# A change to a kernel

A Trainium2 kernel in raw Bass. Each change is traced through the code before it is run; then its result is given, and at the end why.

## The inputs

From the reference program:

~~~python
D_MODEL = 1024
BATCH = 1
SEQ = 256
DEPTH = 2
ATTN_WIDTH = D_MODEL // 2
RNN_WIDTH = D_MODEL - ATTN_WIDTH
DIFF_HEAD_DIM = 64
N_DIFF_HEADS = ATTN_WIDTH // (2 * DIFF_HEAD_DIM)
V_HEAD_DIM = 2 * DIFF_HEAD_DIM
ROT_DIM = DIFF_HEAD_DIM // 4
ROPE_THETA = 500000.0
LRU_BLOCK = 64
N_LRU_BLOCKS = RNN_WIDTH // LRU_BLOCK
CONV_WIDTH = 4
LRU_C = 8.0
D_FF = 4 * D_MODEL
PLE_DIM = 256
Q_BLOCK = 128
EPS = 1e-6
IN_WIDTH = 3 * ATTN_WIDTH + 2 * RNN_WIDTH
DEPTH_2 = 4
N_MIXERS = 3
N_A = (DEPTH_2 + 2) // 3
N_B = (DEPTH_2 + 1) // 3
N_C = DEPTH_2 // 3
N_HEADS = 16
HEAD_DIM = D_MODEL // N_HEADS
D_FF_2 = ((8 * D_MODEL // 3 + 127) // 128) * 128
ROT_DIM_2 = HEAD_DIM // 4
NEG = -1e30
MOBA_BLOCK = 256
MOBA_TOPK = 3
MOBA_Q_CHUNK = 32
MLA_Q_RANK = 384
MLA_KV_RANK = 256
MLA_NOPE = 64
MLA_ROPE = 32
MLA_V = 64
MLA_IN = MLA_Q_RANK + MLA_KV_RANK + MLA_ROPE
_drawn_inputs = setup_inputs
def setup_inputs(seed=0):
    out = dict(first_inputs(seed))
    for name, value in second_inputs(seed + 1).items():
        if name != "x":
            out[name + "_2"] = value
    return out
def setup_inputs(seed=0):
    import zlib
    import numpy as np
    out = dict(_drawn_inputs(seed))
    spreads = {}
    factors = {'lam_q': 3.231,
     'b_gate_a': 8.0,
     'b_gate_x': 8.0,
     'g_ple': 6.744,
     'norm_ffn1_2': 4.065,
     'norm_ffn2_2': 4.866,
     'mla_q_norm_2': 8.0,
     'mla_kv_norm_2': 8.0,
     'final_norm_2': 2.783}
    for name, (base, spread) in spreads.items():
        noise = np.random.default_rng([zlib.crc32(name.encode()), seed]).standard_normal(out[name].shape)
        drawn = base * np.exp(spread * noise) if base else spread * noise
        out[name] = __import__('jax').numpy.asarray(drawn.astype(out[name].dtype))
    for name, factor in factors.items():
        out[name] = (out[name] * factor).astype(out[name].dtype)
    return out
~~~

## The kernel

This version passes the check below. Parts that the changes do not touch are left out, as marked.

~~~python
import math
from contextlib import ExitStack
import numpy as np
import concourse.bass as bass
from concourse import mybir
P = 128
SEQ, D = 256, 1024
TT = SEQ // P
KT = D // P
CH = 2048
RAW, SPLIT = 6, 3
HALF = CH // 2
DEPTH_A, DEPTH_B = 2, 4
D_FF_A = 4 * D
D_FF_B = ((8 * D // 3 + 127) // 128) * 128
PAIRS_A = D_FF_A // SEQ
PAIRS_B = D_FF_B // SEQ
HEADS, HD = 16, 64
# ... lines 19 to 22 left out
EPS = 1e-6
# ... lines 24 to 34 left out
N_NORMS = 3 * DEPTH_A + 1 + 3 * DEPTH_B + 1
# ... lines 36 to 48 left out
    def sig(self, name, key, by=1):
        sem = self.sem(name)
        self.count[name] += by
        assert (name, key) not in self.marks, (name, key)
        self.marks[name, key] = self.count[name]
        return sem, by
    def when(self, name, key):
        return self.sem(name), 1 if self.known is None else self.known[name, key]
def phases():
# ... lines 58 to 67 left out
    out.append(("end", 0, c, n))
    return out
def write(nc, known, stream, x, pT, positions, gains, gains_T, lam_qk, lru_cols, gates, consts, out):
# ... lines 71 to 74 left out
    with ctx:
# ... lines 76 to 78 left out
        sig, when = S.sig, S.when
# ... lines 80 to 82 left out
        h = sb("h", [P, TT, D])
        xn = sb("xn", [P, TT, D])
# ... lines 85 to 87 left out
        gain = sb("gain", [P, D])
        gain_T = sb("gain_T", [P, N_NORMS + 1, KT])
# ... lines 90 to 119 left out
        a_bd = xn[:, 0, :].rearrange("p (m f) -> p m f", m=8)
# ... lines 121 to 123 left out
        b_q, b_k, b_v = cut(0, KT, SEQ), cut(2048, KT, SEQ), cut(4096, TT, D)
        s_l, s_w = [[cut(6144 + 1536 * i + 768 * j, 2, CAUSAL) for j in range(2)] for i in range(2)]
        m_q, m_k, m_v = cut(0, HEADS, SEQ), cut(4096, HEADS, SEQ), cut(8192, TT, D)
        p_in = cut(4096, 2, SEQ)
        partner = [gain[:, 512 * j:512 * j + 512] for j in range(2)]
        m_pT = [cut(6144 + 2 * CAUSAL * i, 2, CAUSAL) for i in range(2)]
        flat_xn = xn[:, :, :].rearrange("p a b -> p (a b)")
# ... lines 131 to 146 left out
        def split_hi(act, c, j=0, i=0):
# ... lines 148 to 153 left out
            act.activation(w_hi[:, k % SPLIT, :], raw[:, k % RAW, :], ACT.Copy).then_inc(hi_done, 1)
# ... lines 155 to 161 left out
        QUARTERS = [slice(0, HALF // 2), slice(HALF // 2, HALF), slice(HALF, CH)]
        def part_hi(act, j):
            act.wait_ge(*(when("half_in", 0) if j < 2 else (raw_full[0], 16)))
            p = QUARTERS[j]
            act.activation(w_hi[:, 0, p], raw[:, 0, p], ACT.Copy).then_inc(*(sig("part_hi", j) if j < 2 else (hi_done, 1)))
# ... lines 167 to 229 left out
        def wide(w, s, kt, n):
            return w[:, s, kt * D + n * 512:kt * D + n * 512 + 512]
# ... lines 232 to 236 left out
        WARM, warm = 10, xn[:, 0, 0:P]
# ... lines 238 to 249 left out
        def flip_lower(pe, n):
# ... lines 251 to 254 left out
            return before_last if n + 1 != N_NORMS - 1 else None
# ... lines 256 to 264 left out
        def x_high(act, n, b):
            act.wait_ge(*when("transposed", (n, b)))
            for kt in (2 * b, 2 * b + 1):
                last = act.activation(xT[:, kt, 0, :], tb[:, b, (kt % 2) * SEQ:(kt % 2 + 1) * SEQ], ACT.Copy,
                                      scale=gain_T[:, n, kt:kt + 1])
# ... lines 270 to 273 left out
        def factor_act(act, n, kind):
            for t in range(TT):
                h_ready(act, n, t, 0)
                h_ready(act, n, t, 1)
                to = xn[:, t, :] if n != BRIDGE + 1 else cut(4096 + D * t, D)
                act.activation(to, h[:, t, :], ACT.Square, accum_out=ss[:, t:t + 1]).then_inc(*sig("sumsq", (n, t)))
            if n == BRIDGE + 1:
                for t in range(TT):
                    act.wait_ge(*when("gained", t))
                    act.activation(cut(4096 + D * (2 + t), D), xn[:, t, :], ACT.Square,
                                   accum_out=ss2[:, t:t + 1]).then_inc(*sig("sumsq", (BRIDGE, t)))
                act.wait_ge(*when("meansq", BRIDGE))
                act.activation(rms, ms, ACT.Sqrt).then_inc(*sig("root", BRIDGE))
            if kind != "mlp":
                root_act(act, n)
        def root_act(act, n):
            act.wait_ge(*when("meansq", n))
            act.activation(rms, ms, ACT.Sqrt).then_inc(*sig("root", n))
        def spread_act(act, n, kind):
            if kind not in ("mlp", "ple", "end"):
                act.wait_ge(*when("spread", n))
                act.activation(rb, acc[:, 3, 0:SEQ] if kind == "ffn" else tb[:, 3, 0:SEQ], ACT.Copy).then_inc(*sig("rb", n))
        def spread(pe, n, to=tb[:, 3, 0:SEQ]):
            pe.wait_ge(*when("diag", n))
            pe.matmul(to, every, diag, start=True, stop=True).then_inc(*sig("spread", n))
        def newton(dve, root, mean, a, b, out_, key):
            dve.wait_ge(*when("root", key))
            dve.reciprocal(a, root).then_inc(*sig("own", (key, "rc")))
            dve.wait_ge(*when("own", (key, "rc")))
            dve.tensor_tensor(b, a, a, ALU.mult).then_inc(*sig("own", (key, "sq")))
            dve.wait_ge(*when("own", (key, "sq")))
            dve.tensor_tensor(b, b, mean, ALU.mult).then_inc(*sig("own", (key, "xm")))
            dve.wait_ge(*when("own", (key, "xm")))
            dve.tensor_scalar(b, b, -0.5, 1.5, ALU.mult, ALU.add).then_inc(*sig("own", (key, "nt")))
            dve.wait_ge(*when("own", (key, "nt")))
            dve.tensor_tensor(out_, b, a, ALU.mult).then_inc(*sig("own", (key, "rstd")))
            dve.wait_ge(*when("own", (key, "rstd")))
# ... lines 311 to 319 left out
        def factor_dve(dve, n, kind):
            if n == BRIDGE + 1:
                for t in range(TT):
                    dve.wait_ge(*when("sumsq", (n, t)))
                dve.tensor_scalar(ms, ss, 1.0 / D, EPS, ALU.mult, ALU.add).then_inc(*sig("meansq", BRIDGE))
                newton(dve, rms, ms, r0, r1, first_rstd, BRIDGE)
                dve.tensor_tensor(r2, first_rstd, first_rstd, ALU.mult).then_inc(*sig("own", "bridge0"))
# ... lines 327 to 329 left out
                dve.tensor_tensor(ss2, ss2, r2, ALU.mult).then_inc(*sig("own", "bridge1"))
                dve.wait_ge(*when("own", "bridge1"))
                dve.tensor_scalar(ms, ss2, 1.0 / D, EPS, ALU.mult, ALU.add).then_inc(*sig("meansq", n))
                newton(dve, rms, ms, r0, r1, rstd, n)
                dve.tensor_tensor(rstd, rstd, first_rstd, ALU.mult).then_inc(*sig("own", "bridge2"))
                dve.wait_ge(*when("own", "bridge2"))
            else:
                for t in range(TT):
                    dve.wait_ge(*when("sumsq", (n, t)))
                dve.tensor_scalar(ms, ss, 1.0 / D, EPS, ALU.mult, ALU.add).then_inc(*sig("meansq", n))
                newton(dve, rms, ms, r0, r1, rstd, n)
            if kind == "mlp":
                dve.tensor_tensor(row_scale, rstd, rstd, ALU.mult).then_inc(*sig("own", (n, "scale")))
                dve.wait_ge(*when("own", (n, "scale")))
            if kind == "ffn":
                dve.tensor_scalar(row_scale, rstd, 0.5, None, ALU.mult).then_inc(*sig("own", (n, "scale")))
                dve.wait_ge(*when("own", (n, "scale")))
            if kind == "ple":
                dve.nop().then_inc(*sig("rstd", n))
# ... lines 349 to 376 left out
        def residual(dve, n, c_last, scale=None):
            for nn in range(2):
                for t in range(TT):
                    if (t, nn) == (1, 1):
                        if n + 1 != N_NORMS - 1:
# ... lines 382 to 386 left out
                    dve.scalar_tensor_tensor(hv, acc[:, 2 * t + nn, :], 1.0 if scale is None else scale[:, t:t + 1], hv,
                                             ALU.mult, ALU.add).then_inc(*sig("h_new", (n + 1, t, nn)))
# ... lines 389 to 427 left out
        def up_part(k, pair, part):
            p = slice(part * SEQ, (part + 1) * SEQ)
# ... lines 430 to 445 left out
        def mlp_act(act, l, c, n):
            base = HT[("mlp", l)]
            def low(k, j, i=0):
# ... lines 449 to 451 left out
                act.activation(two(f_bu), up_part(k or None, 0, 1), ACT.Copy).then_inc(hid_b, 1)
            def hidden(k, i=0):
                act.wait_ge(hid_t, base + 1 + k + 3 * i)
                act.activation(hid[:, k % 3, :, 0, :], two(f_hid), ACT.Copy).then_inc(hid_hi, 1)
# ... lines 456 to 465 left out
        def mlp_dve(dve, l, c, n):
            base, bb = HT[("mlp", l)], BB[("mlp", l)]
            def hidden(k, j, i=0):
                used(dve, c + j, i)
                dve.wait_ge(hid_b, bb + 1 + k + 3 * i)
                dve.tensor_tensor(two(f_up), up_part(k or None, 0, 0), two(f_bu), ALU.add).then_inc(hid_v, 1)
# ... lines 472 to 510 left out
        def ffn_act(act, f, c, n):
            base, bg = HT[("ffn", f)], BG[("ffn", f)]
            def low_gate(k, j, i=0):
# ... lines 514 to 516 left out
                act.activation(two(f_bg), up_part(k or None, 0, 1), ACT.Copy).then_inc(hid_b, 1)
# ... lines 518 to 520 left out
            def low_up(k, j, i=0):
# ... lines 522 to 524 left out
                act.activation(two(f_bu), up_part(k, 1, 1), ACT.Copy).then_inc(hid_b, 1)
            def hidden(k, i=0):
                act.wait_ge(hid_t, base + 1 + k + 2 * i)
                act.activation(hid[:, k % 2, :, 0, :], two(f_hid), ACT.Copy).then_inc(hid_hi, 1)
# ... lines 529 to 545 left out
        def ffn_dve(dve, f, c, n):
            base, bg, bb = HT[("ffn", f)], BG[("ffn", f)], BB[("ffn", f)]
            def gate_sum(k, j, i=0):
                used(dve, c + j, i)
                dve.wait_ge(hid_b, bb + 1 + 2 * k + 4 * i)
                dve.tensor_tensor(two(f_sum), up_part(k or None, 0, 0), two(f_bg), ALU.add).then_inc(hid_p, 1)
# ... lines 552 to 556 left out
            def up_sum(k, j, i=0):
                used(dve, c + j, i)
                dve.wait_ge(hid_b, bb + 2 + 2 * k + 4 * i)
                dve.tensor_tensor(two(f_up), up_part(k, 1, 0), two(f_bu), ALU.add).then_inc(hid_v, 1)
# ... lines 561 to 577 left out
            if n == BRIDGE + 1:
                for t in range(TT):
                    dve.tensor_scalar(h[:, t, :], xn[:, t, :], first_rstd[:, t:t + 1], None, ALU.mult)
            def turn(i):
                for j in range(2):
                    gate_sum(j + 1, 2 + 3 * j, i)
                    gate(j + 1, i)
                    split_lo(dve, c, 2 + 3 * j + SPLIT, i)
                    up_sum(j + 1, 3 + 3 * j, i)
                    hidden(j + 1, i)
                    split_lo(dve, c, 3 + 3 * j + SPLIT, i)
                    hidden_lo(j + 1, i)
                    if j == 0 or not (isinstance(i, int) and i == LAST_TURN):
                        split_lo(dve, c, 4 + 3 * j + SPLIT, i)
            LAST_TURN = (PAIRS_B - 1) // 2 - 1
            repeat(dve, LAST_TURN + 1, True, turn)
            if f < 2 * DEPTH_B - 1:
                residual(dve, n, c + CHUNKS_FFN - 1, row_scale)
            else:
                end_dve(dve, n, c + CHUNKS_FFN - 1)
# ... lines 598 to 604 stand in the diff
                else:
                    dve.wait_ge(*when("acc_done", (c_last, t, nn)))
# ... lines 607 to 631 stand in the diff
            def square(t, nn):
                h_ready(act, END, t, nn)
                part = slice(nn * 512, (nn + 1) * 512)
                return act.activation(cut(D * t + 512 * nn, 512), h[:, t, part], ACT.Square,
                                      accum_out=e_ss[:, 2 * t + nn:2 * t + nn + 1])
            def root(t):
# ... lines 638 to 662 stand in the diff
            if kind in ("mlp", "ffn"):
                HT[kind, l], BG[kind, l], BB[kind, l] = at
                at[0] += PAIRS_A if kind == "mlp" else PAIRS_B
                at[1] += 0 if kind == "mlp" else PAIRS_B
                at[2] += PAIRS_A if kind == "mlp" else 2 * PAIRS_B
        def ple_pe(pe, l, c, n):
            for j in range(4):
                pe.wait_ge(*when("x_lo", (n, j)))
                rows(pe, c + j, acc_tn, lambda kt: xT[:, 2 * j + kt, :, :], 2, 2, j == 0, j == 3,
                     view=wide, acc_done=("gate", c) if j == 3 else None,
                     before_last=(lambda: flip(pe, n, 1, 1)) if j == 0 else None)
            pe.wait_ge(*when("p_lo", l))
            rows(pe, c + 4, lambda t, nn: tb[:, 2 * nn + t, :], lambda kt: cat[:, 6 + kt, :, :], 2, 2, True, True, view=wide,
                 acc_done=c + 4, before_last=flip_lower(pe, n))
        def ple_act(act, l, c, n):
            act.wait_ge(*when("p_in", l))
            act.activation(cat[:, 6:8, 0, :], p_in, ACT.Copy).then_inc(*sig("p_hi", l))
            for j in range(3):
                split_hi(act, c, j + SPLIT)
            act.preload_act_table_set("sigmoid_and_others")
            act.wait_ge(*when("rstd", n))
            for nn in range(2):
                for t in range(TT):
# ... lines 686 to 689 left out
                    act.activation(xn[:, t, nn * 512:(nn + 1) * 512], acc[:, 2 * t + nn, :], ACT.Sigmoid,
                                   scale=rstd[:, t:t + 1]).then_inc(*sig("gate", (l, t, nn)))
            split_hi(act, c, 3 + SPLIT)
        def ple_dve(dve, l, c, n):
# ... lines 694 to 697 left out
            for nn in range(2):
                for t in range(TT):
# ... lines 700 to 705 left out
                    g, hv = xn[:, t, nn * 512:(nn + 1) * 512], h[:, t, nn * 512:(nn + 1) * 512]
                    dve.tensor_tensor(g, tb[:, 2 * nn + t, :], g, ALU.mult).then_inc(*sig("own", ("ple", l, t, nn)))
                    dve.wait_ge(*when("own", ("ple", l, t, nn)))
                    dve.tensor_tensor(hv, hv, g, ALU.add).then_inc(*sig("h_new", (following(n), t, nn)))
# ... lines 710 to 724 left out
        def cat_hi(act, i, g):
            act.wait_ge(*when("head_out", (i, 2 * g + 1)))
            act.activation(cat[:, 2 * g:2 * g + 2, 0, :], two(acc[:, head_bank(g), :]), ACT.Copy).then_inc(*sig("cat_hi", (i, g)))
# ... lines 728 to 760 left out
        def out_dve(dve, n, c):
            def add(t, nn):
                hv = h[:, t, nn * 512:(nn + 1) * 512]
                dve.tensor_tensor(hv, acc_tn(t, nn), hv, ALU.add).then_inc(*sig("h_new", (n + 1, t, nn)))
            dve.wait_ge(*when("acc_done", (c, 0, 0)))
            add(0, 0)
            used(dve, c + 1)
            add(1, 0)
            split_lo(dve, c, 1 + SPLIT)
            dve.wait_ge(*when("acc_done", (c, 0, 1)))
            add(0, 1)
            x_low(dve, n + 1, 0)
            used(dve, c + 3)
            add(1, 1)
# ... lines 775 to 802 left out
        class Feed:
# ... lines 804 to 864 left out
            def some(self, p, part):
                self.run(self.steps[p][part])
        def shift(act, dst, bank, done):
            for a in range(0, P, HD):
                for to, of in ((a, a + HD // 2), (a + HD // 2, a)):
                    last = act.activation(dst[to:to + HD // 2, :], bank[of:of + HD // 2, :], ACT.Copy)
# ... lines 871 to 883 left out
            dve.tensor_tensor(ropeA[:, 1, :], rb, cst[:, C_SINM:C_SINM + SEQ], ALU.mult).then_inc(*sig("own", ("tables", "b", i)))
            dve.wait_ge(*when("own", ("tables", "b", i)))
        def turn_dve(dve, i, c, e):
# ... lines 887 to 890 left out
            dve.tensor_tensor(r, r, sin, ALU.mult).then_inc(*sig("own", ("turn", i, e)))
            dve.wait_ge(*when("own", ("turn", i, e)))
            dve.tensor_tensor(b, b, r, ALU.add).then_inc(*sig("turned", (i, e)))
        def v_take(act, i, c, e):
            used(act, c + e)
            g = e // 3
            for t in range(TT):
                last = act.activation(b_v[:, t, g * SEQ:(g + 1) * SEQ], fed_bank(e)[:, t * SEQ:(t + 1) * SEQ], ACT.Copy,
                                      scale=rstd[:, t:t + 1])
# ... lines 900 to 985 left out
        def softmax_act(act, i, scale, p_T, joined, behind, behind_cat=None):
            for p in range(N_PAIRS + 1):
                if p >= 1:
# ... lines 989 to 992 left out
                    if joined:
                        last = act.activation(p_T(m, None), tb[:, 2:4, 0:CAUSAL], ACT.Copy)
                    else:
                        for u in range(2):
                            last = act.activation(p_T(m, u), tb[:, 2 + u, 0:CAUSAL], ACT.Copy)
                    last.then_inc(*sig("flip_out", (i, m)))
                if p < N_PAIRS:
                    act.wait_ge(*when("top", (i, p)))
                    for u in range(2):
                        hd, dst = 2 * p + u, probs[:, 2 * (p % 2) + u, :]
                        act.activation(dst[:, 0:P], tb[:, u, 0:P], ACT.Exp, bias=nmx[:, hd, 0:1], scale=scale,
                                       accum_out=sm[:, hd, 0:1])
                        last = act.activation(dst[:, P:CAUSAL], tb[:, u, P:CAUSAL], ACT.Exp, bias=nmx[:, hd, 1:2],
                                              scale=scale, accum_out=sm[:, hd, 1:2])
                    last.then_inc(*sig("exps", (i, p)))
                for part in range(3):
                    behind(p, part)
# ... lines 1010 to 1013 left out
        def softmax_dve(dve, i, scale, behind, weights_first=()):
            for p in range(N_PAIRS + 1):
                if p < N_PAIRS:
                    pair = slice(2 * p, 2 * p + 2)
                    dve.wait_ge(*when("scores", (i, p)))
                    dve.tensor_reduce(mx[:, pair, 0], tb[:, 0:2, 0:P], AX.X, ALU.max)
                    dve.tensor_reduce(mx[:, pair, 1], tb[:, 0:2, P:CAUSAL], AX.X, ALU.max).then_inc(*sig("own", ("mx", i, p)))
                    dve.wait_ge(*when("own", ("mx", i, p)))
                    dve.tensor_scalar(nmx[:, pair, :], mx[:, pair, :], -scale, None, ALU.mult).then_inc(*sig("top", (i, p)))
                if p not in weights_first:
                    behind(p, 0)
                if p < N_PAIRS:
                    dve.wait_ge(*when("exps", (i, p)))
                    dve.reciprocal(rs[:, pair, :], sm[:, pair, :]).then_inc(*sig("own", ("rs", i, p)))
# ... lines 1028 to 1050 left out
        def moba_act(act, i, c, n):
            qkv_act(act, "moba", i, c, n)
            steps = PLAN["moba"][1]
            softmax_act(act, i, HD ** -0.5, moba_p_T, True,
                        lambda p, part: feed_act(act, "moba", i, c, c + FED, steps[p][part]))
            out_act(act, c + FED)
        def moba_dve(dve, i, c, n):
            qkv_dve(dve, "moba", i, c, n)
            steps = PLAN["moba"][1]
            def behind(p, part):
                if (p, part) == (6, 1):
                    split_lo(dve, c, FED - 1 + SPLIT)
                feed_dve(dve, "moba", i, c, c + FED, n, steps[p][part])
# ... lines 1064 to 1111 left out
        def stick_act(act, i, c, n):
            qkv_act(act, "stick", i, c, n)
            steps = PLAN["stick"][1]
            def behind(p, part):
                feed_act(act, "stick", i, c, c + FED, steps[p][part])
            act.preload_act_table_set("natural_log_exp_and_others")
            for p in range(N_PAIRS + 1):
                if p < N_PAIRS:
# ... lines 1120 to 1125 left out
                    act.activation(e, e, ACT.Exp, scale=-1.0).then_inc(*sig("own_act", ("e", i, p)))
# ... lines 1127 to 1135 left out
                if p < N_PAIRS:
                    act.wait_ge(*when("keeps", (i, p)))
                    act.activation(keep_hi[:, :, :], s_l[p % 2], ACT.Copy).then_inc(*sig("keeps_hi", (i, p)))
# ... lines 1139 to 1143 left out
        def stick_dve(dve, i, c, n):
            qkv_dve(dve, "stick", i, c, n)
            steps = PLAN["stick"][1]
            def behind(p, part):
                feed_dve(dve, "stick", i, c, c + FED, n, steps[p][part])
            own_keys = strict.unsqueeze(1).unsqueeze(1).to_broadcast([P, 2, 2, P])
            for p in range(N_PAIRS + 1):
                if p < N_PAIRS:
# ... lines 1152 to 1155 left out
                    dve.scalar_tensor_tensor(L, z_banks(p), 0.0, e, ALU.max, ALU.add).then_inc(*sig("own", ("l", i, p)))
# ... lines 1157 to 1189 left out
        LAT_UNITS = [u for u in LAT_FIRST + [u for step in LAT_STEPS for part in step for u in part] if u[0] != "block"]
# ... lines 1191 to 1206 left out
        class LatFeed(Feed):
# ... lines 1208 to 1224 left out
            def some(self, p, part):
                self.run(LAT_STEPS[p][part])
# ... lines 1227 to 1245 left out
            def k(self, unit, g, b):
# ... lines 1247 to 1251 left out
                for f in range(2):
                    o = lat_bank(unit)[:, f * SEQ:(f + 1) * SEQ]
                    for kt in range(2):
                        a = kt * D + (2 * b + f) * P
# ... lines 1256 to 1260 left out
            def v(self, unit, g, t):
                pe, k = self.pe, self.c + UP_KV[g]
                s, o = k % SPLIT, lat_bank(unit)
                for kt in range(2):
                    a_hi, a_lo = kv_T[:, kt, 0, t * P:(t + 1) * P], kv_T[:, kt, 1, t * P:(t + 1) * P]
                    at_ = kt * D + 512
# ... lines 1267 to 1274 left out
        def lat_act(act, i, c, units):
            for unit in units:
                if unit[0] == "q" and unit[1] in (2, 5):
                    split_hi(act, c, UP_Q[Q_ENDS[unit[1]]] + SPLIT)
                if unit[0] == "k":
# ... lines 1280 to 1282 left out
                    for u in range(2):
                        last = act.activation(m_k[0:HD, at_ + u:at_ + u + 3:2, :], two(lat_bank(unit)[HD * u:HD * u + HD, :]), ACT.Copy)
                    last.then_inc(*sig("k_taken", (i, g, b)))
                if unit[0] == "v":
# ... lines 1287 to 1293 left out
                    act.activation(m_v[:, t, g * 512:(g + 1) * 512], lat_bank(unit), ACT.Copy).then_inc(*sig("v_out", (i, g, t)))
# ... lines 1295 to 1355 left out
        def mla_act(act, i, c, n):
            def root(k):
                act.wait_ge(*when("lat_ms", (i, k)))
                act.activation(s8[2][:, 2 * k:2 * k + 2], s8[1][:, 2 * k:2 * k + 2], ACT.Sqrt).then_inc(*sig("root", ("mla", i, k)))
            def q_hi(j, src):
                act.activation(q_T[:, j, 0, :], src, ACT.Copy, scale=gain_T[:, N_NORMS, 2 + j:3 + j])
# ... lines 1362 to 1365 left out
            root(0)
            act.wait_ge(*when("lat_spread", (i, 0)))
            act.activation(kv_rb, tb[:, 2, 0:SEQ], ACT.Copy).then_inc(*sig("kv_rb", i))
# ... lines 1369 to 1372 left out
            for j in range(2):
                act.activation(kv_T[:, j, 0, :], kv_s[:, j * SEQ:(j + 1) * SEQ], ACT.Copy,
                               scale=gain_T[:, N_NORMS, j:j + 1]).then_inc(*sig("kv_hi", (i, j)))
# ... lines 1376 to 1381 left out
            root(1)
# ... lines 1383 to 1385 left out
            softmax_act(act, i, MLA_HD ** -0.5, lambda m, u: l_pT[u], False,
                        lambda p, part: lat_act(act, i, c, LAT_STEPS[p][part]),
                        lambda p: lat_behind_cat(act, c, p))
            out_act(act, c + W_O)
        def mla_dve(dve, i, c, n):
            rstd2 = s8[0][:, 0:2]
            def stats(k):
                two_ = slice(2 * k, 2 * k + 2)
                raw_ss, rk = s8[0][:, 2 + 2 * k:4 + 2 * k], s8[1][:, 4 + 2 * k:6 + 2 * k]
                dve.wait_ge(*when("lat_ss", (i, k)))
                dve.tensor_tensor(raw_ss, tb[:, k, 0:2], rstd2, ALU.mult).then_inc(*sig("own", ("lat_ss", i, k)))
                dve.wait_ge(*when("own", ("lat_ss", i, k)))
                dve.tensor_scalar(s8[1][:, two_], raw_ss, -1.0 / LAT_W[k], EPS, ALU.mult, ALU.add).then_inc(*sig("lat_ms", (i, k)))
                newton(dve, s8[2][:, two_], s8[1][:, two_], s8[3][:, two_], s8[4][:, two_], s8[5][:, two_], ("mla", i, k))
                dve.tensor_tensor(rk, s8[5][:, two_], rstd, ALU.mult).then_inc(*sig("own", ("lat_rk", i, k)))
# ... lines 1401 to 1404 left out
            def q_lo(j, src):
                dve.wait_ge(*when("lat_sq", (i, 2 if j else 1)))
                return dve.scalar_tensor_tensor(q_T[:, j, 1, :], src, gain_T[:, N_NORMS, 2 + j:3 + j], q_T[:, j, 0, :],
                                                ALU.mult, ALU.subtract)
            dve.tensor_tensor(rstd2, rstd, rstd, ALU.mult).then_inc(*sig("own", ("rstd2", i)))
# ... lines 1410 to 1421 left out
            for j in range(2):
                dve.wait_ge(*when("kv_hi", (i, j)))
                dve.scalar_tensor_tensor(kv_T[:, j, 1, :], kv_s[:, j * SEQ:(j + 1) * SEQ], gain_T[:, N_NORMS, j:j + 1],
# ... lines 1425 to 1438 left out
            def behind(p, part):
                if (p, part) in ((5, 0), (7, 0)):
                    split_lo(dve, c, (UP_Q[2] if p == 5 else W_O) + SPLIT)
                if part == 1:
# ... lines 1443 to 1566 left out
        def mix_a_act(act, l, c, n):
            par = lru_par[:, l, :]
            def raw_copy(j):
                used(act, c + j)
                act.activation(a_dst(j), two(A_BANK[j]), ACT.Copy).then_inc(*sig("a_raw", (l, j)))
            def exps(hd):
# ... lines 1573 to 1575 left out
                for u in range(2):
                    m, dst = 2 * hd + u, probs[:, 2 * (hd % 2) + u, :]
                    act.activation(dst[:, 0:P], tb[:, u, 0:P], ACT.Exp, bias=nmx[:, m, 0:1], scale=HD ** -0.5,
                                   accum_out=sm[:, m, 0:1])
                    last = act.activation(dst[:, P:CAUSAL], tb[:, u, P:CAUSAL], ACT.Exp, bias=nmx[:, m, 1:2],
                                          scale=HD ** -0.5, accum_out=sm[:, m, 1:2])
                last.then_inc(*sig("exps", ("a", l, hd)))
            def flip_copy(hd):
# ... lines 1584 to 1586 left out
                act.activation(att_T[:, 0:CAUSAL], tb[:, 2, 0:CAUSAL], ACT.Copy).then_inc(*sig("flip_out", ("a", l, hd)))
            def values(j):
                used(act, c + j)
                g = j - V0
                for t in range(TT):
                    last = act.activation(a_v[:, t, g * SEQ:(g + 1) * SEQ], A_BANK[j][:, t * SEQ:(t + 1) * SEQ], ACT.Copy,
                                          scale=rstd[:, t:t + 1])
# ... lines 1594 to 1600 left out
            def root(g):
                act.wait_ge(*when("o_ms", (l, g)))
                act.activation(s8[1][:, 4 * g:4 * g + 4], s8[0][:, 4 * g:4 * g + 4], ACT.Sqrt)\
                   .then_inc(*sig("root", ("a", l, g)))
            def cat_high(g):
                act.wait_ge(*when("o_T", (l, g)))
                act.activation(cat[:, 2 * g:2 * g + 2, 0, :], two(tb[:, g, :]), ACT.Copy, scale=par[:, L_SUB:L_END])\
# ... lines 1608 to 1629 left out
            for t in range(4):
                act.activation(a_a[:, t, :], a_r[:, t, :], ACT.Exp, scale=sp8n[:, 4 * l + t:4 * l + t + 1])
                last = act.activation(a_th[:, t, :], a_r[:, t, :], ACT.Tanh, scale=sp8[:, 4 * l + t:4 * l + t + 1])
# ... lines 1633 to 1652 left out
            for g in range(2):
                act.wait_ge(*when("lru_y", (l, g)))
                act.activation(cat[:, 4 + 2 * g:6 + 2 * g, 0, :], a_gr[:, 2 * g:2 * g + 2, :], ACT.Copy).then_inc(*sig("y_hi", (l, g)))
# ... lines 1656 to 1661 left out
            root(0)
# ... lines 1663 to 1667 left out
            root(1)
# ... lines 1669 to 1671 left out
        def mix_a_dve(dve, l, c, n):
# ... lines 1673 to 1676 left out
            def turn(j):
# ... lines 1678 to 1683 left out
                dve.tensor_tensor(b, b, bank, ALU.add).then_inc(*sig("turned", ("a", l, j)))
            def conv(t):
                dve.wait_ge(*when("a_taken", (l, X0 if t < 2 else X1)))
                for k_ in range(4):
                    src = a_x[:, t, k_:k_ + SEQ]
                    w = par[:, L_CONV + 4 * k_ + t:L_CONV + 4 * k_ + t + 1]
                    if k_ == 0:
                        ins = dve.tensor_scalar(a_xc[:, t, :], src, w, par[:, L_CONVB + t:L_CONVB + t + 1], ALU.mult, ALU.add)
                    else:
                        dve.wait_ge(*when("own", ("cv", l, t, k_ - 1)))
                        ins = dve.scalar_tensor_tensor(a_xc[:, t, :], src, w, a_xc[:, t, :], ALU.mult, ALU.add)
                    ins.then_inc(*(sig("conv", (l, t)) if k_ == 3 else sig("own", ("cv", l, t, k_))))
            def stats(hd):
                pair = slice(2 * hd, 2 * hd + 2)
                dve.wait_ge(*when("scores", ("a", l, hd)))
                dve.tensor_reduce(mx[:, pair, 0], tb[:, 0:2, 0:P], AX.X, ALU.max)
                dve.tensor_reduce(mx[:, pair, 1], tb[:, 0:2, P:CAUSAL], AX.X, ALU.max).then_inc(*sig("own", ("mx", "a", l, hd)))
                dve.wait_ge(*when("own", ("mx", "a", l, hd)))
                dve.tensor_scalar(nmx[:, pair, :], mx[:, pair, :], -(HD ** -0.5), None, ALU.mult).then_inc(*sig("top", ("a", l, hd)))
            def weights(hd):
                p0, p1 = [probs[:, 2 * (hd % 2) + u, :] for u in range(2)]
                dve.wait_ge(*when("exps", ("a", l, hd)))
                dve.reciprocal(rs[:, 2 * hd:2 * hd + 2, :], sm[:, 2 * hd:2 * hd + 2, :]).then_inc(*sig("own", ("rs", "a", l, hd)))
# ... lines 1707 to 1710 left out
                dve.scalar_tensor_tensor(p1[:, 0:P], p1[:, 0:P], cf[:, 0:1], p0[:, 0:P], ALU.mult, ALU.add)
                dve.scalar_tensor_tensor(p1[:, P:CAUSAL], p1[:, P:CAUSAL], cf[:, 1:2], p0[:, P:CAUSAL], ALU.mult,
                                         ALU.add).then_inc(*sig("weights", ("a", l, hd)))
# ... lines 1714 to 1719 left out
            def sub_mean(g):
                four = slice(4 * g, 4 * g + 4)
                for hd in (2 * g, 2 * g + 1):
                    dve.wait_ge(*when("o_sq", (l, hd)))
                dve.tensor_scalar(s8[0][:, four], s8[2][:, four], 1.0 / P, EPS, ALU.mult, ALU.add).then_inc(*sig("o_ms", (l, g)))
            def sub_norm(g):
                four = slice(4 * g, 4 * g + 4)
                newton(dve, s8[1][:, four], s8[0][:, four], s8[3][:, four], s8[4][:, four], s8[5][:, four], ("a", l, g))
# ... lines 1728 to 1749 left out
            dve.tensor_tensor(rb_sin, rb, ropeA[:, 1, :], ALU.mult).then_inc(*sig("own", ("tables", l)))
# ... lines 1751 to 1758 left out
            dve.tensor_tensor(a_i[:, :, :], a_i[:, :, :], a_xc[:, :, :], ALU.mult).then_inc(*sig("own", ("ix", l)))
# ... lines 1760 to 1762 left out
            dve.scalar_tensor_tensor(a_th[:, :, :], a_r[:, :, :], 1.0, a_th[:, :, :], ALU.add, ALU.mult).then_inc(*sig("lru_m", l))
# ... lines 1764 to 1768 left out
            dve.tensor_tensor(a_i[:, :, :], a_i[:, :, :], a_th[:, :, :], ALU.mult).then_inc(*sig("own", ("b", l)))
            turn(Q1)
            dve.wait_ge(*when("own", ("b", l)))
            for t in range(4):
                last = dve.tensor_tensor_scan(a_xc[:, t, :], a_a[:, t, :], a_i[:, t, :], 0.0, ALU.mult, ALU.add)
# ... lines 1774 to 1782 left out
            for g in range(2):
                part = slice(2 * g, 2 * g + 2)
                dve.tensor_tensor(a_gr[:, part, :], a_gr[:, part, :], a_xc[:, part, :], ALU.mult).then_inc(*sig("lru_y", (l, g)))
            weights(2)
            for g in range(2):
                part = slice(2 * g, 2 * g + 2)
                dve.wait_ge(*when("y_hi", (l, g)))
                dve.tensor_tensor(cat[:, 4 + 2 * g:6 + 2 * g, 1, :], a_gr[:, part, :], cat[:, 4 + 2 * g:6 + 2 * g, 0, :],
# ... lines 1791 to 1807 left out
        def start_act(act):
# ... lines 1809 to 1811 left out
            act.activation(t8b, t8a, ACT.Exp, scale=-1.0).then_inc(*sig("own_act", "st0"))
# ... lines 1813 to 1817 left out
        def in_turn(dve, part):
            steps = [0]
            def own(ins):
                steps[0] += 1
                ins.then_inc(*sig("own", (part, steps[0])))
                dve.wait_ge(*when("own", (part, steps[0])))
            return own
        def start_dots(dve):
# ... lines 1826 to 1831 left out
            dve.tensor_reduce(dots, prod.rearrange("p (a d) -> p a d", a=4), AX.X, ALU.add).then_inc(*sig("dots", 0))
            dve.scalar_tensor_tensor(t8a.rearrange("p (l t) -> p l t", l=2), lru_par[:, :, L_LAM:L_SUB], -1.0,
                                     lru_par[:, :, L_LAM:L_SUB], ALU.mult, ALU.max).then_inc(*sig("lam_abs", 0))
        def start_factors(dve):
            own = in_turn(dve, "factors")
            dve.wait_ge(*when("dexp", 0))
            for l in range(DEPTH_A):
# ... lines 1839 to 1841 left out
                own(dve.tensor_scalar(lam[:, l:l + 1], lam[:, l:l + 1], -init, None, ALU.add))
# ... lines 1843 to 1845 left out
            own(dve.tensor_tensor(sp8, sp8, t8b, ALU.add))
            own(dve.tensor_scalar(sp8, sp8, 8.0, None, ALU.mult))
            dve.tensor_scalar(sp8n, sp8, -1.0, None, ALU.mult).then_inc(*sig("factors", 0))
        def start_angles(dve):
# ... lines 1850 to 1856 left out
            own(dve.tensor_scalar(turns, ang, 1.0 / (2 * math.pi), magic, ALU.mult, ALU.add))
# ... lines 1858 to 1861 left out
            for part in (p1, p2, p3):
                own(dve.scalar_tensor_tensor(ang, turns, -part, ang, ALU.mult, ALU.add))
            own(dve.tensor_scalar(ang, ang, 3.1415925, -3.1415925, ALU.min, ALU.max))
            own(dve.scalar_tensor_tensor(tmp, ang, -1.0, ang, ALU.mult, ALU.max))
            dve.tensor_scalar(angc, tmp, -1.0, math.pi / 2, ALU.mult, ALU.add).then_inc(*sig("angle", 0))
# ... lines 1867 to 1873 left out
            S.sem(n_) for n_ in ("hid_t", "hid_u", "hid_v", "hid_g", "hid_hi", "hid_lo", "hid_p", "hid_b")]
        block = ctx.enter_context(nc.Block())
        @block.sync
        def _(sp):
            xv = x.rearrange("(t p) d -> p t d", p=P)
            def load(k, row):
                sp.dma_start(raw[:, k, :], stream[row, :, :]).then_inc(raw_full[k], 16)
            def x_half(j):
                for t in range(TT):
                    part = slice(j * 512, (j + 1) * 512)
                    sp.dma_start(h[:, t, part], xv[:, t, part]).then_inc(*sig(f"x_in{t}{j}", 0, 16))
            x_half(0)
            sp.dma_start(raw[:, 0, 0:HALF], stream[0, :, 0:HALF]).then_inc(*sig("half_in", 0, 16))
            x_half(1)
            sp.dma_start(raw[:, 0, HALF:CH], stream[0, :, HALF:CH]).then_inc(raw_full[0], 16)
            load(1, 1)
            sp.dma_start(cst[:, C_ROT:C_END], consts[:, C_ROT:C_END]).then_inc(*sig("const_in", 0, 16))
            for k in range(2, RAW):
                load(k, k)
            with sp.Fori(0, N_CHUNKS // RAW - 1) as i:
# ... lines 1894 to 1905 stand in the diff
            pool.wait_ge(*when("half_in", 0))
            pool.dma_start(ropeA[:, 1, :].bitcast(mybir.dt.int32), positions.partition_broadcast(P)).then_inc(*sig("places_in", 0, 16))
            pool.wait_ge(raw_full[1], 16)
            pool.dma_start(lru_par[:, :, :], lru_cols).then_inc(*sig("start_in", 0, 16))
            pool.dma_start(cut(0, 512), lam_qk.partition_broadcast(P)).then_inc(*sig("start_in", 1, 16))
            for kind, l, c, n in PHASES:
                if kind == "mix_a":
                    pool.wait_ge(*when("sumsq", (n, 1)))
                    pool.dma_start(a_bd, gates[l, :, :]).then_inc(*sig("gates_in", l, 16))
                if n == BRIDGE + 1:
                    pool.wait_ge(*when("gain_in", BRIDGE))
                    pool.wait_ge(*when("h_new", (n, 1, 1)))
                    for t in range(TT):
                        pool.wait_ge(*when("h_new", (n, t, 1)))
                        pool.tensor_tensor(xn[:, t, :], h[:, t, :], gain[:, :], ALU.mult).then_inc(*sig("gained", t))
                if kind == "mlp":
                    pool_lo(pool, c + CHUNKS_MLP - 2 + SPLIT)
                if kind == "ffn" and l != 2 * DEPTH_B - 1:
                    pool_lo(pool, c + CHUNKS_FFN - 2 + SPLIT)
                if kind == "ple":
                    pool.wait_ge(*when("h_new", (n - 1, 1, 1)))
                    pool.dma_start(p_in, pT[l, :, :, :]).then_inc(*sig("p_in", l, 16))
                    if l == DEPTH_A - 1:
                        pool.dma_start(gain[:, :], gains[0, :].partition_broadcast(P)).then_inc(*sig("gain_in", BRIDGE, 16))
                if kind == "mla":
                    pool.wait_ge(*when("kr_done", l))
                    for g in range(2):
                        pool.tensor_copy(m_k[HD:P, 8 * g:8 * g + 8, :],
                                         kr_buf[HD:P, :].unsqueeze(1).to_broadcast([P - HD, 8, SEQ]))\
# ... lines 1935 to 1940 stand in the diff
        def _(pe):
            last_kind = None
            pe.wait_ge(*when("warm", 0))
            for _ in range(WARM):
                pe.matmul(acc[:, 3, 0:P], warm, warm, start=True, stop=True)
            pe.wait_ge(*when("ident_in", 0))
            for kind, l, c, n in PHASES[:-1]:
                norm_pe(pe, n, last_kind)
                MIX[kind][0](pe, l, c, n)
                last_kind = kind
        @block.scalar
        def _(act):
            act.dma_start(cst[:, 0:C_ROT], consts[:, 0:C_ROT]).then_inc(*sig("ident_in", 0, 16))
            act.dma_start(gain_T[:, :, :], gains_T).then_inc(*sig("gain_T_in", 0, 16))
            act.preload_act_table_set("sqrt_and_others")
            act.wait_ge(*when("gain_T_in", 0))
            last_kind = None
            for kind, l, c, n in PHASES:
                if n == 0:
# ... lines 1960 to 1967 left out
                elif kind != "end":
                    norm_act(act, n)
                    split_hi(act, c, -1 + SPLIT)
                if kind != "end":
# ... lines 1972 to 1977 left out
                if kind != "end":
# ... lines 1979 to 1983 left out
        def _(dve):
            dve.memset(warm, 0.0).then_inc(*sig("warm", 0))
            last_kind = None
            for kind, l, c, n in PHASES:
# ... lines 1988 to 2009 left out
                elif kind != "end":
# ... lines 2011 to 2019 left out
                elif kind != "end" and n:
# ... lines 2021 to 2023 left out
                if kind != "end":
# ... lines 2025 to 2033 left out
def constants():
# ... lines 2035 to 2054 left out
    for f in (0, HD):
        for half_ in range(2):
            c[f + half_ * (r // 2):f + (half_ + 1) * (r // 2), C_FREQ] = inv
            rows_ = slice(f + half_ * (HD // 2), f + half_ * (HD // 2) + r // 2)
# ... lines 2059 to 2073 left out
def row_chunks(w):
    return list(w.reshape(w.shape[0] // (2 * P), 2, P, D).transpose(0, 2, 1, 3).reshape(-1, P, 2 * D))
# ... lines 2076 to 2078 left out
def lay_stream(a):
# ... lines 2080 to 2097 left out
    for i in range(DEPTH_B):
        swiglu("ffn1", i)
        kind = MIXERS[i]
        if kind == "mla":
# ... lines 2102 to 2110 left out
            up_kv = [row_chunks(ukv[:, :, 8 * g:8 * g + 8, :].reshape(MLA_KVR, D))[0] for g in range(2)]
            out.extend([up_kv[0], up_q[0], up_q[1], up_kv[1], up_q[2]])
            out.extend(block_chunks(a["mla_w_o_2"][0]))
        else:
            w = a["sb_w_qkv_2"][i // 3] if kind == "stick" else a["moba_w_qkv_2"][0]
            o = a["sb_w_o_2"][i // 3] if kind == "stick" else a["moba_w_o_2"][0]
            q, k, v = (w[:, at:at + D] for at in (0, D, 2 * D))
            if kind == "moba":
                q, k = partners_apart(q), partners_apart(k)
            q, k, v = (column_chunks(part) for part in (q, k, v))
# ... lines 2121 to 2126 left out
def lay_out(a):
# ... lines 2128 to 2134 left out
    latent = np.concatenate([a["mla_kv_norm_2"][0], a["mla_q_norm_2"][0], np.zeros((D - MLA_KVR - MLA_QR,), np.float32)])
# ... lines 2136 to 2147 left out
    return {
# ... lines 2149 to 2152 left out
        "gains": np.stack([gains[BRIDGE], gains[N_NORMS - 1]]),
        "gains_T": np.ascontiguousarray(np.stack(gains + [latent]).reshape(N_NORMS + 1, KT, P).transpose(2, 0, 1)),
# ... lines 2155 to 2159 left out
def kernel(**inputs):
# ... lines 2161 to 2165 left out
    def declare(nc):
        aps = [nc.dram_tensor("in_" + k, v.shape, mybir.dt.from_np(v.dtype), kind="ExternalInput").ap()
               for k, v in arrays.items()]
        return aps + [nc.dram_tensor("out", (SEQ, D), mybir.dt.float32, kind="ExternalOutput").ap()]
    nc = write_program(new, declare)
    r = run(nc, [{"in_" + k: v for k, v in arrays.items()}], core_ids=[0])
    return r.results[0]["out"].reshape(1, SEQ, D)
~~~

## The check

Each version is built for the chip and then run in the instruction-level simulator with its race detector on. The run must end, and the outputs must be finite and agree with the reference within bounds. A version can fail by a data race, a semaphore race, a deadlock, NaN or inf, wrong values, a read of memory that it has not written, or a refusal by the build. The simulator fills memory that was never written with NaN and refuses most reads of bytes that still belong to an earlier tile. The race detector takes semaphore waits and drains, with what follows from them, as order. Queue order serves between TensorE's matmuls and transposes, except in the row-tile case below; on another engine it does not order a compute instruction's write after an earlier compute instruction's read, whatever the distance. It also counts as data races, when nothing orders them, two engines on one PSUM bank and 32-partition quadrant, reads included; two matmuls from different row tiles of one tiling mode into one bank and quadrant; and two Pool instructions in which different Q7 cores both read or both write the same 16 partitions, the cores being counted from each operand's start partition. A wait on an engine's compute instruction covers its earlier compute instructions. Most reads of SBUF or PSUM bytes last written under another tensor's name are refused, padding included.

## Change 1, to the kernel above

~~~diff
--- before.py
+++ after.py
@@ -598,7 +598,6 @@
         END = N_NORMS - 1
         e_ss, e_ms, e_rms, e_r0, e_r1, e_rstd = [s8[i] for i in range(6)]
         def end_dve(dve, n, c_last):
-            dve.wait_ge(*when("gain_in", END))
             def add(t, nn):
                 if (t, nn) == (1, 1):
                     used(dve, c_last)
@@ -607,25 +606,37 @@
                 hv = h[:, t, nn * 512:(nn + 1) * 512]
                 dve.scalar_tensor_tensor(hv, acc[:, 2 * t + nn, :], row_scale[:, t:t + 1], hv,
                                          ALU.mult, ALU.add).then_inc(*sig("h_new", (END, t, nn)))
+            def half_mean(t):
+                dve.wait_ge(*when("first_sq", t))
+                dve.tensor_scalar(e_ss[:, 4 + t:5 + t], e_ss[:, 2 * t:2 * t + 1], 1.0 / D, EPS, ALU.mult,
+                                  ALU.add).then_inc(*sig("own", ("end", t)))
             def mean(t):
+                dve.wait_ge(*when("own", ("end", t)))
                 dve.wait_ge(*when("sumsq", (END, t)))
-                dve.tensor_tensor(e_ss[:, 4 + t:5 + t], e_ss[:, 2 * t:2 * t + 1], e_ss[:, 2 * t + 1:2 * t + 2],
-                                  ALU.add).then_inc(*sig("own", ("end", t)))
-                dve.wait_ge(*when("own", ("end", t)))
-                dve.tensor_scalar(e_ms[:, t:t + 1], e_ss[:, 4 + t:5 + t], 1.0 / D, EPS, ALU.mult,
-                                  ALU.add).then_inc(*sig("meansq", (END, t)))
+                dve.scalar_tensor_tensor(e_ms[:, t:t + 1], e_ss[:, 2 * t + 1:2 * t + 2], 1.0 / D, e_ss[:, 4 + t:5 + t],
+                                         ALU.mult, ALU.add).then_inc(*sig("meansq", (END, t)))
             def factor(t):
                 one = slice(t, t + 1)
-                newton(dve, e_rms[:, one], e_ms[:, one], e_r0[:, one], e_r1[:, one], e_rstd[:, one], (END, t))
-                dve.nop().then_inc(*sig("end_rstd", t))
+                dve.wait_ge(*when("root", (END, t)))
+                dve.reciprocal(e_r0[:, one], e_rms[:, one]).then_inc(*sig("own", ("end_rc", t)))
+                dve.wait_ge(*when("own", ("end_rc", t)))
+                dve.scalar_tensor_tensor(e_r1[:, one], e_r0[:, one], e_ms[:, one], e_r0[:, one], ALU.mult,
+                                         ALU.mult).then_inc(*sig("own", ("end_sq", t)))
+                dve.wait_ge(*when("own", ("end_sq", t)))
+                dve.scalar_tensor_tensor(e_rstd[:, one], e_r1[:, one], -3.0, e_r0[:, one], ALU.add,
+                                         ALU.mult).then_inc(*sig("end_rstd", t))
             add(0, 0)
             add(0, 1)
+            half_mean(0)
             add(1, 0)
             mean(0)
             add(1, 1)
             factor(0)
+            half_mean(1)
             mean(1)
             factor(1)
+            dve.wait_ge(*when("end_gain", 0))
+            dve.wait_ge(*when("end_rstd", 1))
             dve.scalar_tensor_tensor(xn[:, 1, 512:D], h[:, 1, 512:D], e_rstd[:, 1:2], gain[:, 512:D], ALU.mult,
                                      ALU.mult).then_inc(*sig("end_half", 0))
         def end_act(act):
@@ -638,25 +649,31 @@
                 act.wait_ge(*when("meansq", (END, t)))
                 act.activation(e_rms[:, t:t + 1], e_ms[:, t:t + 1], ACT.Sqrt).then_inc(*sig("root", (END, t)))
             act.preload_act_table_set("sqrt_and_others")
-            square(0, 0)
+            square(0, 0).then_inc(*sig("first_sq", 0))
             square(0, 1).then_inc(*sig("sumsq", (END, 0)))
-            square(1, 0)
             root(0)
+            square(1, 0).then_inc(*sig("first_sq", 1))
             square(1, 1).then_inc(*sig("sumsq", (END, 1)))
             root(1)
             for t in range(TT):
                 act.wait_ge(*when("end_rstd", t))
-                act.wait_ge(*when("end_gained", (t, 1 - t)))
-                part = slice(0, D) if t == 0 else slice(0, 512)
-                act.activation(xn[:, t, part], xn[:, t, part], ACT.Copy, scale=e_rstd[:, t:t + 1])\
-                   .then_inc(*sig("normed", (t, 1)))
+                act.wait_ge(*when("end_gained", (t, 0)))
+                act.activation(xn[:, t, 0:512], xn[:, t, 0:512], ACT.Copy, scale=e_rstd[:, t:t + 1])\
+                   .then_inc(*sig("normed", (t, 0)))
+            act.wait_ge(*when("normed", (1, 0)))
+            act.dma_start(out[P:2 * P, 0:512], xn[:, 1, 0:512]).then_inc(*sig("stored_half", 0, 16))
+            act.wait_ge(*when("stored_half", 0))
         def end_pool(pool):
-            pool.wait_ge(*when("gain_in", END))
             for t in range(TT):
                 for nn in range(2 - t):
                     part = slice(nn * 512, (nn + 1) * 512)
                     h_ready(pool, END, t, nn)
+                    if (t, nn) == (0, 0):
+                        pool.wait_ge(*when("end_gain", 0))
                     pool.tensor_tensor(xn[:, t, part], h[:, t, part], gain[:, part], ALU.mult).then_inc(*sig("end_gained", (t, nn)))
+            pool.wait_ge(*when("end_gained", (0, 1)))
+            pool.wait_ge(*when("end_rstd", 0))
+            pool.tensor_scalar(xn[:, 0, 512:D], xn[:, 0, 512:D], e_rstd[:, 0:1], None, ALU.mult).then_inc(*sig("scaled", 0))
         HT, BG, BB = {}, {}, {}
         at = [0, 0, 0]
         for kind, l, c, n in PHASES:
@@ -1894,12 +1911,12 @@
                 for k in range(RAW):
                     sp.wait_ge(lo_done, k + 1 + RAW * i)
                     load(k, i * RAW + (RAW + k))
-            for t in range(TT):
-                sp.wait_ge(*when("normed", (t, 1)))
-                if t:
-                    sp.wait_ge(*when("end_half", 0))
-                sp.dma_start(out[t * P:(t + 1) * P, :], xn[:, t, :]).then_inc(*sig("stored", t, 16))
-            sp.wait_ge(*when("stored", TT - 1))
+            sp.wait_ge(*when("scaled", 0))
+            sp.wait_ge(*when("normed", (0, 0)))
+            sp.dma_start(out[0:P, :], xn[:, 0, :]).then_inc(*sig("stored", 0, 16))
+            sp.wait_ge(*when("end_half", 0))
+            sp.dma_start(out[P:2 * P, 512:D], xn[:, 1, 512:D]).then_inc(*sig("stored", 1, 16))
+            sp.wait_ge(*when("stored", 1))
         @block.gpsimd
         def _(pool):
             pool.memset(a_x[:, :, 0:3], 0.0).then_inc(*sig("zeroed", "x"))
@@ -1935,6 +1952,8 @@
                             .then_inc(*sig("k_rope", (l, g)))
                     pool.wait_ge(*when("h_new", (n + 1, 1, 1)))
                     pool.dma_start(gain[:, :], gains[1, :].partition_broadcast(P)).then_inc(*sig("gain_in", N_NORMS - 1, 16))
+                    pool.wait_ge(*when("gain_in", N_NORMS - 1))
+                    pool.tensor_scalar(gain[:, :], gain[:, :], -0.5, None, ALU.mult).then_inc(*sig("end_gain", 0))
                 if kind == "end":
                     end_pool(pool)
         @block.tensor
~~~

### Trace

1. Hunks in order.
 - `end_dve` loses `wait_ge(gain_in END)`. It gains `half_mean(t)`, which writes `e_ss` column 4+t. `mean` becomes one `scalar_tensor_tensor`. `factor` becomes three instructions with `own` keys `("end_rc", t)` and `("end_sq", t)`. Two waits come before the last xn write.
 - `end_act`: `first_sq` is added, `root(0)` moves ahead of `square(1, 0)`, both normalising copies cover columns 0:512, and ACT issues one store on `stored_half`.
 - `end_pool`: the gain wait moves and a scaling of `xn[:, 0, 512:D]` signals `scaled`.
 - Sync: stores are one full row block and one half block, both on `stored`.
 - Pool in the mla phase: waits for gain, then multiplies it by -0.5 and signals `end_gain`.

2. Does the algebra hold? The old chain, with a = 1/root, gave a(1.5 - 0.5·ms·a²). The new one gives `e_r1` = (a·ms)·a = ms·a², then `e_rstd` = (ms·a² - 3)·a, which is -2 times the old value. Gain is scaled by -0.5, and (-2)(-0.5) = 1. Each output element must meet both factors exactly once:
 - xn[:,0,0:512]: Pool h·gain, ACT scale `e_rstd[:, 0:1]`.
 - xn[:,0,512:D]: Pool h·gain, Pool scale `e_rstd[:, 0:1]`.
 - xn[:,1,0:512]: Pool h·gain, since `range(2 - 1)` gives nn=0 only, then ACT scale `e_rstd[:, 1:2]`.
 - xn[:,1,512:D]: DVE h·`e_rstd[:, 1:2]`·gain.
 All four quarters carry both, once.

3. Mean: column 4 = c0/D + EPS, and `e_ms` column 0 = c1·(1/D) + column 4, so EPS enters once. For t=1: column 5 = c2/D + EPS and `e_ms` column 1 = c3/D + column 5. The old code wrote columns 4 and 5 too, and `s8[0][:, 4 * g:4 * g + 4]` at g=1 reaches column 7, so the width suffices. The sum matches the old one up to rounding.

4. Is anything else reading gain after the -0.5? `partner` lies in gain. The load of `gains[1]` already overwrote gain at this point in the mla phase, and the old end relied on its contents surviving. The new write follows that DMA through `pool.wait_ge(*when("gain_in", N_NORMS - 1))`. Pool had waited for `gain_in` BRIDGE (16) before this load, so 32 is reached only with the second load complete. Any later partner write would have spoiled the old result. No second consumer appears in the printed lines.

5. Readers of the scaled gain. Pool executes `h_ready`, then `wait_ge(end_gain 0)` before its first product, and that wait serves its later products. DVE has `dve.wait_ge(*when("end_gain", 0))` directly before its only gain read. The removed `gain_in` waits guarded only gain reads at the end; the DVE adds read `acc`, `row_scale` and `h`. Did the removed DVE wait also order xn against Pool? Pool writes other xn quarters, so no bytes are shared.

6. DVE schedule by hand: add(0,0), add(0,1), half_mean(0) waits `first_sq` 1; ACT's `square(0, 0)` needs only h(0,0). Then add(1,0), and mean(0) waits `own ("end",0)` and `sumsq (END,0)`, raised by `square(0, 1)`. It gives meansq 0. ACT's `root(0)` now stands before `square(1, 0)` and waits on that meansq, whose instruction needs nothing from `square(1, *)`. DVE does add(1,1), and factor(0) waits root 0. half_mean(1) then waits `first_sq` 2, raised by `square(1, 0)` after root(0). mean(1) waits for square(1,1), which needs h(1,1), already added. factor(1) waits root(1). No cycle arises.

7. Same-engine hazards on DVE, where the Trainium skill says the drain alone does not make a read-after-write safe:
 - `e_r0` is read after `end_rc`, and `e_r1` after `end_sq`.
 - `e_ms` is read by factor after `root`, which ACT raised after waiting `meansq`.
 - Column 4+t is read after `own ("end", t)`.
 - The last instruction reads `e_rstd[:, 1:2]` and h(1,1). The added `wait_ge(end_rstd 1)` is value 2 and covers the earlier add too. The old nop and newton's closing wait are thereby replaced.
 Write-after-read: factor(0) and factor(1) use columns 0 and 1, so their bytes are disjoint, and no new instruction overwrites its own chain's inputs.

8. ACT and Pool on xn. `end_gained` counts (0,0)=1, (0,1)=2, (1,0)=3. ACT at t=0 waits 1, which covers xn[:,0,0:512]; at t=1 it waits 3. Could ACT's copy of row block 0 collide with Pool's product on 512:D now that ACT waits only 1? ACT touches columns 0:512, Pool 512:1024, so not. Pool's in-place scale waits `end_gained (0,1)`, ordering it after its own product, and `end_rstd` 1 orders the scalar. Both Pool operands start at partition 0, so core assignments agree.

9. The new Pool gain scale stands behind `tensor_copy` on `m_k[HD:P]`, whose core numbering starts at 64. Is that pair ordered? Pool waits `h_new (n+1,1,1)`, which comes after the mixer's output and thus after the consumers of m_k, then the DMA wait. The consuming waits of `k_rope` are in unprinted lines; the touched buffers differ in any case. The following `pool_lo` is in the old position.

10. Stores. Sync waits `scaled` and `normed (0,0)`=1 and then stores all of xn[:,0,:], both halves being final. It waits `end_half` before storing xn[:,1,512:D]. ACT waits `normed (1,0)`=2 before its own DMA reads xn[:,1,0:512]; that wait is necessary because queue position would not prove completion. DRAM targets `out[P:2P, 0:512]` and `out[P:2P, 512:D]` are disjoint. `stored` reaches 32 only with both Sync stores complete, so the wait on 32 is sound; `stored_half` waits 16. All of `out` is written.

11. Semaphores: `first_sq` has ACT as sole incrementer, `end_gain` and `scaled` Pool, `end_rstd` DVE, `normed` ACT. `sig` rejects repeated keys; the new ones are unique, and `end_gain` key 0 is signed once because the mla load key could occur only once already. Every new `when` key has a `sig`. Four names are added against the 256 semaphores on the core, of which some are reserved; the total is not printed. `square` returns an instruction without an increment, so `.then_inc` is its first.

12. Legality: `scalar_tensor_tensor` with a [P,1] fp32 pointer scalar or an immediate is used elsewhere on DVE. Pool's `tensor_scalar` operands are SBUF, so the ban on Pool touching PSUM is not met. An ACT-issued store is a plain fp32 copy, which the Trainium skill allows on that queue ("DMA: Bandwidth & Descriptors"). ACT Copy and Sqrt need no new table.

13. Weighing: no fault found. The riskiest new access is the final DVE instruction, reading Pool-scaled gain and a just-written `e_rstd`; `end_gain` and `end_rstd` 1 close it. Remaining doubt lies in the unprinted `h_ready` and any unseen gain reader. The forecast is a pass.

Verdict before the run: it passes the check (chance of passing: 90 in 100).

### Result

The version passed the check. It also gave the right result on a Trainium2 chip.

## Why change 1 passed

A near version failed with a semaphore race:

~~~text
SemaphoreRace: SP (I-132) waits for semaphore $123 normed >= 2, which can be met by Pool (I-203) (incremented it to 1), Activation (I-13270) (incremented it to 2) and also by Activation (I-13270) (incremented it to 2), Activation (I-13273) (incremented it to 3): on hardware the wait may pass after either.
~~~

From that version to this one:

~~~diff
--- before.py
+++ after.py
@@ -674,5 +674,5 @@
             pool.wait_ge(*when("end_gained", (0, 1)))
             pool.wait_ge(*when("end_rstd", 0))
-            pool.tensor_scalar(xn[:, 0, 512:D], xn[:, 0, 512:D], e_rstd[:, 0:1], None, ALU.mult).then_inc(*sig("normed", (0, 1)))
+            pool.tensor_scalar(xn[:, 0, 512:D], xn[:, 0, 512:D], e_rstd[:, 0:1], None, ALU.mult).then_inc(*sig("scaled", 0))
         HT, BG, BB = {}, {}, {}
         at = [0, 0, 0]
@@ -1912,6 +1912,6 @@
                     sp.wait_ge(lo_done, k + 1 + RAW * i)
                     load(k, i * RAW + (RAW + k))
-            for nn in range(2):
-                sp.wait_ge(*when("normed", (0, nn)))
+            sp.wait_ge(*when("scaled", 0))
+            sp.wait_ge(*when("normed", (0, 0)))
             sp.dma_start(out[0:P, :], xn[:, 0, :]).then_inc(*sig("stored", 0, 16))
             sp.wait_ge(*when("end_half", 0))
~~~

The likeliest break is the store of row block 0. It now needs two producers: Pool scales `xn[:, 0, 512:D]` and ACT scales `xn[:, 0, 0:512]`. The passing version gives each its own semaphore. `sp.wait_ge(*when("scaled", 0))` can be met only by Pool. `sp.wait_ge(*when("normed", (0, 0)))` is value 1 on a semaphore that only ACT raises, and ACT's first `normed` increment is the row block 0 copy.

In the near version Pool signalled `("normed", (0, 1))` on the semaphore that ACT uses. Its message counts Pool as the increment to 1, then ACT (I-13270) to 2 and ACT (I-13273) to 3, and SP waited for `normed >= 2`. ACT's two copies, of row block 0 and row block 1, could supply both counts while Pool had not finished. SP would then store `xn[:, 0, :]` with its upper half unscaled by `e_rstd`. Nothing makes ACT's second copy wait for Pool's scaling: it waits only for `end_rstd` 1 and `end_gained (1, 0)`, and Pool issues that product before the scaling. That chip outcome is not run.

The deciding rule, that a wait must not be satisfiable by different sets of increments, comes from the message. The counts follow from `sig` in the code.

The trace in hindsight. The forecast was right. Steps 10 and 11 decide it: the store waits on `scaled` and `normed (0,0)`=1, and step 11 names Pool as the incrementer of `scaled` and ACT of `normed`.

Step 9's "the touched buffers differ in any case" closes nothing: the Pool hazard is counted by 16-partition groups read or written by different cores, not by buffer. What orders the pair is the wait on `h_new (n + 1, 1, 1)`, through consumers in left-out lines.

Step 13 named the last DVE instruction as the riskiest access; the near run points to the row block 0 store.

The simulator pass settles the doubts about `h_ready` and a further gain reader for the checker; the chip run separately gave the right result.

To carry over. When work on a stored tile is split between two engines, check that each wait before the store can be met only by the increments it is meant for; a second engine raising a shared counter can be replaced by a later increment from the first.
